# A change to a kernel

A Trainium2 kernel in Tile. Each change is traced through the code before it is run; then its result is given, and at the end why.

## The inputs

From the reference program:

~~~python
D_MODEL = 1024
BATCH = 1
SEQ = 256
DEPTH = 2
N_A_LAYERS = DEPTH // 2
N_B_LAYERS = DEPTH - N_A_LAYERS
HEAD_DIM = 64
SB_HEADS = D_MODEL // HEAD_DIM
NSA_HEADS = D_MODEL // HEAD_DIM
NSA_KV_GROUPS = 4
NSA_HPG = NSA_HEADS // NSA_KV_GROUPS
CMP_LEN = 32
CMP_STRIDE = 16
CMP_HIDDEN = 256
SEL_LEN = 64
SEL_TOPK = 16
WINDOW = 512
D_FF = 4 * D_MODEL
ROPE_THETA = 500000.0
ROT_DIM = HEAD_DIM // 4
Q_BLOCK = 128
NORM_EPS = 1e-5
NEG = -1e30
FORCED_SCORE = 1e6
kernel_name = "yoco_stickbreaking_nsa_hybrid"
_drawn_inputs = setup_inputs
def setup_inputs(seed: int = 0) -> dict:
    key = jax.random.key(seed)
    ks = jax.random.split(key, 16)
    f32 = jnp.float32
    def w(k, shape, fan_in):
        return jax.random.normal(k, shape, f32) * fan_in ** -0.5
    x = jax.random.normal(ks[0], (BATCH, SEQ, D_MODEL), f32)
    norm_gain = 1.0 + 0.02 * jax.random.normal(ks[1], (DEPTH, 2, D_MODEL), f32)
    sb_w_qkv = w(ks[2], (N_A_LAYERS, D_MODEL, 3 * SB_HEADS * HEAD_DIM), D_MODEL)
    sb_w_o = w(ks[3], (N_A_LAYERS, SB_HEADS * HEAD_DIM, D_MODEL), SB_HEADS * HEAD_DIM)
    kv_norm = 1.0 + 0.02 * jax.random.normal(ks[4], (D_MODEL,), f32)
    nsa_w_kv = w(ks[5], (D_MODEL, 3 * 2 * NSA_KV_GROUPS * HEAD_DIM), D_MODEL)
    cmp_pos = 0.1 * jax.random.normal(ks[6], (2, CMP_LEN, HEAD_DIM), f32)
    cmp_w1 = w(ks[7], (2, CMP_LEN * HEAD_DIM, CMP_HIDDEN), CMP_LEN * HEAD_DIM)
    cmp_w2 = w(ks[8], (2, CMP_HIDDEN, HEAD_DIM), CMP_HIDDEN)
    nsa_w_q = w(ks[9], (N_B_LAYERS, D_MODEL, NSA_HEADS * HEAD_DIM + 3 * NSA_HEADS), D_MODEL)
    nsa_gate_b = 0.1 * jax.random.normal(ks[10], (N_B_LAYERS, 3 * NSA_HEADS), f32)
    nsa_w_o = w(ks[11], (N_B_LAYERS, NSA_HEADS * HEAD_DIM, D_MODEL), NSA_HEADS * HEAD_DIM)
    mlp_w1 = w(ks[12], (DEPTH, D_MODEL, D_FF), D_MODEL)
    mlp_w2 = w(ks[13], (DEPTH, D_FF, D_MODEL), D_FF)
    final_norm = 1.0 + 0.02 * jax.random.normal(ks[14], (D_MODEL,), f32)
    return {"x": x, "norm_gain": norm_gain, "sb_w_qkv": sb_w_qkv, "sb_w_o": sb_w_o,
            "kv_norm": kv_norm, "nsa_w_kv": nsa_w_kv, "cmp_pos": cmp_pos, "cmp_w1": cmp_w1,
            "cmp_w2": cmp_w2, "nsa_w_q": nsa_w_q, "nsa_gate_b": nsa_gate_b, "nsa_w_o": nsa_w_o,
            "mlp_w1": mlp_w1, "mlp_w2": mlp_w2, "final_norm": final_norm}
def setup_inputs(seed=0):
    import zlib
    import numpy as np
    out = dict(_drawn_inputs(seed))
    spreads = {}
    factors = {'kv_norm': 8.0, 'cmp_pos': 3.185, 'nsa_gate_b': 6.347, 'final_norm': 2.868}
    for name, (base, spread) in spreads.items():
        noise = np.random.default_rng([zlib.crc32(name.encode()), seed]).standard_normal(out[name].shape)
        drawn = base * np.exp(spread * noise) if base else spread * noise
        out[name] = __import__('jax').numpy.asarray(drawn.astype(out[name].dtype))
    for name, factor in factors.items():
        out[name] = (out[name] * factor).astype(out[name].dtype)
    return out
~~~

## The kernel

This version passes the check below. Parts that the changes do not touch are left out, as marked.

~~~python
import heapq
from contextlib import ExitStack
import concourse.bass as bass
import concourse.tile as tile
from concourse import mybir
from concourse._compat import with_exitstack
F32 = mybir.dt.float32
F32R = mybir.dt.float32r
BF16 = mybir.dt.bfloat16
AF = mybir.ActivationFunctionType
OP = mybir.AluOpType
AX = mybir.AxisListType
P = 128
D = 1024
T = 2
NK = D // P
NH = 16
DH = 64
NP = NH // 2
NG = 4
NC = 15
DFF = 4096
# ... lines 23 to 29 stand in the diff
GELU_C = 2.0 * 0.7978845608028654
C_ANY, C_COS, C_SIN, C_BLK, C_PW, C_ROT, C_ROS, C_CMT, C_CB, C_END = (
    0, 2, 34, 66, 74, 78, 334, 590, 846, 1102)
HW = 3 * P + 2
LAG = 200
class Order:
# ... lines 36 to 56 left out
    def run(self, until):
        while True:
# ... lines 59 to 82 left out
            if t is None or t > until:
# ... lines 84 to 89 left out
    def need(self, *chains):
        for c in chains:
            while not c.done:
                c.hurry()
                t = self.run(self.t)
                assert t is not None or c.done, "nothing left to wait for"
                if not c.done:
                    self.run(t)
            self.now = max(self.now, c.when + 20)
            self.run(self.now)
class Chain:
    def __init__(self, order, gen, rank, t):
        self.o, self.gen, self.rank, self.done, self.when = order, gen, rank, False, 0.0
        self.left, self.after, self.mine = 0, [], []
        order.at(t, self.step)
    def step(self):
        try:
            x = next(self.gen)
        except StopIteration:
            self.done, self.when = True, self.o.t
            for f in self.after:
                f()
            return
        if isinstance(x, Chain):
            if x.done:
                self.step()
            else:
                x.after.append(self.step)
# ... lines 118 to 139 left out
def hybrid_kernel(ctx, tc, x, xt, eye, gcols, gfin, wqk, wv, wo0, wkv, wvs, wq, wg, wo1, w1, w2, cw1, cw2, cpos, gate_b, consts, out):
    nc = tc.nc
    cp = ctx.enter_context(tc.tile_pool(name="cp", bufs=1))
    wp = ctx.enter_context(tc.tile_pool(name="wp", bufs=3))
    sp = ctx.enter_context(tc.tile_pool(name="sp", bufs=2))
    ps = ctx.enter_context(tc.tile_pool(name="ps", bufs=1, space=bass.MemoryType.PSUM))
    ctx.enter_context(tc.manual_schedule())
    o = Order()
    def go(gen, rank=1, lag=LAG):
        return Chain(o, gen, rank, o.now + lag)
# ... lines 150 to 152 left out
    def slot(i, shape, dt, name):
        return cp.tile(shape, dt, tag=f"e{i}", name=name, bufs=1)
    def wide_slot(i, shape, dt, name):
        return cp.tile(shape, dt, tag=f"x{i}", name=name, bufs=1)
    def B(i, name, dt=F32):
        return ps.tile([P, 512], dt, tag=f"b{i}", name=name, bufs=1)
    H = 1024
# ... lines 160 to 162 left out
    def feed(src, n, kind="w", parts=1, cuts=1, own=False, only=None):
        loads.append((src, n, cuts, own))
        return item(kind, only or n, [len(loads) - 1], parts)
    def item(kind, n, ls, parts=1):
        items.append((kind, n, ls, parts, len(home)))
        home.extend([len(items) - 1] * parts)
        return len(items) - 1
    def feed2(src, kind="w"):
        return [feed(src[:, h * H:(h + 1) * H], H, kind) for h in range(2)]
    i_v0 = [feed(wv[:, n * 512:(n + 1) * 512], 512, parts=2, cuts=2 - n, own=True) for n in range(2)]
    i_v = [feed(wv[:, k * D:(k + 1) * D], D, parts=1 + (k < 4), cuts=1 + (k == 1), own=True) for k in range(1, NK)]
    i_qk = [feed2(wqk[p]) for p in range(NP)]
    i_o0 = [[feed2(wo0[n, i]) for n in range(2)] for i in range(2)]
    def feed_mlp(layer):
        first = [[feed(w1[layer, c][:, h * H:(h + 1) * H], H) for c in range(2)] for h in range(2)]
        wa, wb = [[first[h][c] for h in range(2)] for c in range(2)], []
        def one(c, h):
            wa[c].append(feed(w1[layer, c][:, h * H:(h + 1) * H], H))
        def two(c, wide):
            s = [w2[layer, c][:, h * H:(h + 1) * H] for h in range(2)]
            fast = c in FAST[layer]
            x = feed(s[0], H, own="x" if fast else False)
            if fast:
                loads.append((s[1], H, 1, "y"))
# ... lines 187 to 191 left out
            if fast:
                b = item("b", H, ls)
                wb.append([x, y, item("a", H, ls), b])
                pairs[b] = pairs[wb[-1][2]] = x, y
            else:
                wb.append([x, feed(s[1], H)])
# ... lines 198 to 201 left out
                one(c, 1)
            two(c - 2, c >= 4)
        for c in (NFC - 2, NFC - 1):
# ... lines 205 to 225 stand in the diff
        raws, lands, gone, cur, path, extra, pool, open, four = [], [], 0, -1, 0.0, 0.0, None, False, None
    ws = Weights()
    ring = [l for l in range(len(loads)) if not loads[l][3]]
# ... lines 229 to 234 left out
    before, prior = [], []
    for i in range(len(items)):
        same = [x for x in range(i) if (items[x][0] in "ab") == (items[i][0] in "ab") and items[x][0] != "r"]
        cap = NT if items[i][0] in "ab" else NB
        before.append(same[-cap] if len(same) >= cap else -1)
        same = [x for x in range(i) if (items[x][0] in "ab") == (items[i][0] in "ab")]
# ... lines 241 to 245 left out
    def fetch():
        l = len(ws.raws)
        src, n, cuts, own = loads[l]
        if own in ("x", "y"):
            raw = ws.four[[q[own == "y"] for q in quads].index(l) % 4][:, slice(0, H) if own == "x" else slice(H, 2 * H)]
        elif own:
            raw = ws.pool.tile([P, n], F32, name=f"rv{l}", bufs=1)
        else:
            raw = wp.tile([P, H], F32, tag="raw", name="raw", bufs=NR)
# ... lines 255 to 269 left out
    def pump():
        while ws.open and len(ws.raws) < len(loads):
            l = len(ws.raws)
            if loads[l][3] == "x":
                if ws.four is None:
# ... lines 275 to 289 left out
    def whole_part(i, p):
        off = items[i][4]
        if prior[i] is not None:
            yield ws.his[prior[i]]
        ws.his[off].finish()
    def room(i, p):
        off = items[i][4]
        if p or prior[i] is not None:
            yield ws.his[off + p - 1 if p else prior[i]]
        while ws.gone <= before[i]:
            w = Waiter()
# ... lines 301 to 303 left out
    def cast(m, a, b, on="A"):
# ... lines 305 to 307 left out
    def split(i, p):
# ... lines 309 to 312 left out
        raw = ws.raws[ls[0]][:, r]
        if ws.made[i] is None:
            ws.made[i] = [wp.tile([P, H], F32R, tag=t, name=t, bufs=NB) for t in ("wh", "wl")]
        hi, lo = (x[:, r] for x in ws.made[i])
        yield cast(m, hi, raw, "D" if i == i_v0[1] and p else "A")
        ws.his[off + p].finish()
        yield {"D": (150 + 1.045 * m, lambda: nc.vector.tensor_sub(lo, raw, f32(hi)), True)}
        used(ls[0])
    def add_by_queue(to, other):
        w = Waiter()
        def issue():
# ... lines 324 to 326 left out
            o.at(max(ws.path, ws.extra) + 5800, w.finish)
        return {"G": (1300, issue, False)}, w
    def sums(i, p):
# ... lines 330 to 334 left out
        if kind == "b" and items[ix][4] in ws.early:
# ... lines 336 to 339 left out
            ready.finish()
# ... lines 341 to 343 left out
        elif kind == "b":
            op, w = add_by_queue(q[:, 3], loads[ls[0]][0][:, 512:H])
# ... lines 346 to 349 left out
            ready.finish()
# ... lines 351 to 356 left out
        if kind == "a" and items[ix][4] not in ws.early:
            op, w = add_by_queue(q[:, 0], loads[ls[1]][0][:, 512:H])
# ... lines 359 to 361 left out
        ws.made[i] = hi, lo = [ws.tp.tile([P, H], F32R, name=t, bufs=NT) for t in ("th", "tl")]
        hi2, lo2 = (t.rearrange("p (a q) -> p a q", a=2) for t in (hi, lo))
        yield cast(H, hi2, both)
        ws.his[off].finish()
        yield {"D": (150 + 1.045 * H, lambda: nc.vector.tensor_sub(lo2, both, f32(hi2)), True)}
        for l in ls:
            used(l)
    class Waiter(Chain):
        def __init__(self):
            self.done, self.when, self.after, self.rank = False, 0.0, [], 0
        def finish(self):
            self.done, self.when = True, o.t
            for f in self.after:
                f()
        def hurry(self, rank=0):
            pass
    ws.his = [Waiter() for _ in home]
    ws.waiting = []
    ws.early = [items[wb[FAST[l][0]][0]][4] for l, (wa, wb) in enumerate(i_m)]
    ws.ones = {q[0]: Waiter() for q in quads}
    def W(i, part=None):
        if i > ws.cur:
            ws.cur = i
            for q in range(i, min(i + 4, len(items))):
                for c in ws.parts[q] or ():
                    c.hurry(rank_of(q))
        while any(ws.parts[q] is None for q in range(i + 1)):
            o.run(o.run(o.t))
        for p in range(items[i][3]) if part is None else (part,):
            for q in range(items[i][4] + p + 1):
                c = ws.parts[home[q]][q - items[home[q]][4]]
                if not c.done:
                    c.hurry()
            o.need(ws.parts[i][p])
        return ws.raws[items[i][2][0]] if items[i][0] == "r" else ws.made[i]
    def gone(x):
        for i in x if isinstance(x, list) else [x]:
            assert ws.gone == i, (ws.gone, i)
            ws.gone += 1
            if items[i][0] == "r":
                used(items[i][2][0])
        now, ws.waiting = ws.waiting, []
        for w in now:
            o.at(o.now, w.finish)
# ... lines 406 to 411 left out
    def mm3(o_, a, b, first, last):
        mm(o_, a[0], b[0], first, False)
        mm(o_, a[0], b[1], False, False)
        mm(o_, a[1], b[0], False, last)
# ... lines 416 to 418 left out
    def tok(xt_, k, t):
        return xt_[0][:, k, t * P:(t + 1) * P], xt_[1][:, k, t * P:(t + 1) * P]
    def both(xt_, k):
        return xt_[0][:, k, :], xt_[1][:, k, :]
    def cut(hl, a, b):
        return hl[0][:, a:b], hl[1][:, a:b]
# ... lines 425 to 451 left out
    def xt_evac(pt, j, b, half, gi, xt_, rank=0.3):
        k = 4 * half + 2 * b + j
        g = gc[:, gi * NK + k:gi * NK + k + 1]
        def one():
            yield act(256, lambda: nc.scalar.activation(xt_[0][:, k, :], pt[b][:, j, :], AF.Copy, scale=g), 60)
            yield dve(256, lambda: nc.vector.scalar_tensor_tensor(
                xt_[1][:, k, :], pt[b][:, j, :], g, f32(xt_[0][:, k, :]), op0=OP.mult, op1=OP.subtract), 60)
        return go(one(), rank)
# ... lines 460 to 494 left out
    def mlp(layer, gi, x_, ch, pt, rs, pus, accs, extra, mid, order, ends, late, ap):
# ... lines 496 to 505 left out
        banks = {"z": pus[0][0], 1: extra[0], 2: accs[0], 3: accs[2], 4: accs[1], 5: accs[3], 6: extra[1], 7: extra[2]}
        held = []
# ... lines 508 to 517 left out
        def half(c, hT, h):
# ... lines 519 to 639 left out
        for c in range(2, NFC):
            if c == 5:
                scaled = go(scales(), 3)
# ... lines 643 to 691 left out
    def layer0(ap):
# ... lines 693 to 727 left out
        def v_proj(k):
            o.need(in_x[k])
            i = i_v[k - 1]
            for n in range(2):
                c = cut(W(i, n if k < 4 else None), n * 512, (n + 1) * 512)
                for a, b in ((0, 0), (1, 0), (0, 1)):
                    for t in range(T):
                        mm(pv[t][n], tok(xn, k, t)[a], c[b], False, k == NK - 1 and b == 1)
            gone(i)
# ... lines 737 to 778 left out
        by = ap.tile([P, T, 2], F32, name="by", bufs=1)
# ... lines 780 to 793 left out
        live = {}
# ... lines 795 to 834 left out
        def scores(g):
            zs = [[B(4 + 2 * j + hd, "z") for hd in range(2)] for j in range(2)]
            qks = []
            for j in range(2):
                qkT, ch = live.pop(("q", 2 * g + j))
                o.need(*ch)
                qks.append(qkT)
            o.tick(90)
            for j in range(2):
                for hd in range(2):
                    r = slice(hd * DH, (hd + 1) * DH)
                    mm(zs[j][hd][:, 0:256], qks[j][r, 0, P:2 * P], qks[j][r, 1, :], True, False, 2.0)
                for hd in range(2):
                    r = slice(hd * DH, (hd + 1) * DH)
                    mm(zs[j][hd][:, 256:384], qks[j][r, 0, 0:P], qks[j][r, 1, 0:P], False, True, 2.0)
                got = []
                live["e", 2 * g + j] = got, go(soft(2 * g + j, zs[j], got), 1 + 0.01 * g)
            o.tick(90)
        def turn(g, i, b):
            if i == 0:
                live["t", g] = slot(1 + g % 2, [P, 2, 2, 384], F32, "sbt"), []
            at, chains = live["t", g]
            at = at.rearrange("p j h c -> p (j h c)")
            pt = B(b, "pa")
            for c in range(4):
                j, hd, m = (4 * i + c) // 6, (4 * i + c) // 3 % 2, (4 * i + c) % 3
                got, ch = live["e", 2 * g + j]
                o.need(ch)
                p0 = hd * HW + (257, 0, P)[m]
                tr(pt[:, c * P:(c + 1) * P], got[0][:, p0:p0 + P], ident)
            into = at[:, i * 512:(i + 1) * 512]
            def gen():
                yield {"A": (590, lambda: nc.scalar.copy(into, pt), False), "D": (685, lambda: nc.vector.tensor_copy(into, pt), False)}
            chains.append(go(gen(), 0.9))
        def values(g, b):
            a, chains = live.pop(("t", g))
            o.need(*chains, *vc)
            o.tick(90)
            po = B(b, "po")
            for j in range(2):
                p = 2 * g + j
                for b in range(2):
                    for hd in range(2):
                        r = slice(hd * DH, (hd + 1) * DH)
                        cs = slice(p * P + hd * DH, p * P + (hd + 1) * DH)
# ... lines 880 to 887 left out
        for g in range(3):
            p = 2 * g + 2
            proj(p, 0, 10)
            if g:
                turn(g - 1, 0, 2)
                turn(g - 1, 1, 3)
            proj(p, 10, 16)
            if g:
                turn(g - 1, 2, 2)
            scores(g)
# ... lines 898 to 901 left out
        acc = [[B(2, "acc00"), B(3, "acc10")], [None, None]]
        out_part(oT, acc, i_o0, 0, (0, 1), oc[0:1])
        for i in range(3):
            turn(2, i, (0, 1, 7)[i])
        scores(3)
        oc[2] = values(2, 1)
        acc[1] = [B(0, "acc01"), B(1, "acc11")]
        out_part(oT, acc, i_o0, 0, (2, 3), oc[1:2])
        gone(i_o0[0][0])
        out_part(oT, acc, i_o0, 1, (0, 1, 2, 3))
        gone(i_o0[0][1])
        out_part(oT, acc, i_o0, 0, (4,), oc[2:3])
        for i in range(3):
            turn(3, i, 5 + i)
# ... lines 916 to 919 left out
        gone(i_o0[1][0])
# ... lines 921 to 926 left out
        o.need(*rs)
# ... lines 928 to 932 left out
        gone(i_o0[1][1])
        rs.append(go(res(1, 1, acc[1][1]), 0.2))
        return x1, ch, xt_banks((2, 3)), rs
    def layer1(xk, pt0, ch, ap):
# ... lines 937 to 940 left out
        cw2s = ap.tile([P, 2, 2, DH], F32, name="cw2s")
        nc.sync.dma_start(cw2s, cw2)
        wgr = slot(1, [P, NK, 48], F32, "wgr")
        nc.sync.dma_start(wgr, wg.rearrange("p (k c) -> p k c", k=NK))
        nc.sync.dma_start(cst[:, C_ROT:], consts[:, C_ROT:])
        wgs = ap.tile([P, NK, 2, DH], F32R, name="wgs")
        nc.gpsimd.memset(f32(wgs), 0.0)
        w2d = ap.tile([P, 2, 2, DH], F32, name="w2d")
# ... lines 949 to 951 left out
        nc.gpsimd.memset(kcb, 0.0)
        def small():
            yield act(384, lambda: nc.scalar.copy(wgs[:, :, 0, 0:48], wgr))
# ... lines 955 to 961 stand in the diff
        rstd = [None, None]
        rc = []
        qc = [None] * NK
        xq = x_tiles(0, "q")
        krope = [None, None]
        vsc = []
# ... lines 968 to 970 left out
        def scaled(dst, src, t, n):
            return {"A": (280 + 0.8 * n, lambda: nc.scalar.activation(dst, src, AF.Copy, scale=rstd[t]), False),
                    "D": (215 + 1.045 * n, lambda: nc.vector.tensor_scalar(dst, src, rstd[t], None, op0=OP.mult), False)}
        def key_out(t, pk):
            src = kd[:, t]
            yield scaled(src, pk.rearrange("p (m d) -> p m d", d=DH), t, 512)
# ... lines 977 to 979 left out
            s0 = sin[:, t:t + 1, 0:8].to_broadcast([P, 8, 8])
            s1 = sin[:, t:t + 1, 8:16].to_broadcast([P, 8, 8])
            yield pool(128, lambda: nc.gpsimd.tensor_mul(a, src[:, :, 0:16], c))
# ... lines 983 to 998 stand in the diff
                    rc.extend([go(rstd_of(t, rstd), 0.8) for t in range(T)])
# ... lines 1000 to 1034 stand in the diff
            o.need(smallc, *kd0c)
            pt = B(b, "ptc")
            for gp in range(2):
                for t in range(T):
                    m = c * NG + 2 * gp
                    tr(pt[:, gp * 256 + t * P:gp * 256 + (t + 1) * P],
                       kd0[:, t, m:m + 2].rearrange("p g d -> p (g d)"), ident)
            def gen():
                bs = slot((1, 0)[c], [P, 16, DH], F32, f"blk{c}")
                nc.gpsimd.memset(bs[:, :, M:DH], 0.0)
                b = bs[:, :, 0:M].rearrange("p j (g n) -> p j g n", g=NG)
                def put(g2, hf):
                    r = slice(hf * DH, (hf + 1) * DH)
                    base = pt[g2 * DH:(g2 + 1) * DH, hf:hf + 1]
                    win = bass.AP(tensor=base.tensor, offset=base.offset,
                                  ap=[list(base.ap[0]), [256, 2], [2, 16], [16, NC]])
                    pb = pos[r, c, :][:, None, :, None].to_broadcast([DH, 2, 16, NC])
                    dst = b[r, :, g2:NG:2, :].rearrange("p j g n -> p g j n")
                    return dve(480, lambda: nc.vector.tensor_tensor(dst, win, pb, op=OP.add))
                yield [put(g2, hf) for g2 in range(2) for hf in range(2)]
                blk[c] = bs
            return go(gen(), 1.2)
        def keys_tr(t, b):
            o.need(krope[t])
            pt = B(b, "ptk")
            for gg in range(2):
                for br in range(2):
                    m = br * NG + 2 * gg
                    tr(pt[:, (2 * gg + br) * P:(2 * gg + br + 1) * P], kd[:, t, m:m + 2].rearrange("p g d -> p (g d)"), ident)
            src = pt.rearrange("p (g b k) -> p g b k", g=2, b=2)
            dst = kT[:, :, :, t * P:(t + 1) * P]
            def gen():
                yield {"A": (590, lambda: nc.scalar.copy(dst, src), False), "D": (685, lambda: nc.vector.tensor_copy(dst, src), False)}
            return go(gen(), 0.9)
        def cw_proj(i):
            o.need(*gc_)
            W(i_c[0][i][0]), W(i_c[1][i][0])
            o.tick(90)
            for jj in range(8):
                j = 8 * i + jj
                for c in range(2):
                    if jj == 4:
                        W(i_c[c][i][1])
                    mm(ph[c * DH:(c + 1) * DH, 0:256], blk[c][:, j, :], W(i_c[c][i][jj // 4])[:, jj % 4 * 256:(jj % 4 + 1) * 256],
                       j == 0, j == 15, 2.0)
                if jj % 4 == 3:
                    for c in range(2):
                        gone(i_c[c][i][jj // 4])
# ... lines 1083 to 1085 left out
        def gate_proj(b):
            o.need(smallc)
            gp = B(b, "gp")
            for k in range(NK):
                o.need(qc[k])
                mm(gp, wgs[:, k].rearrange("p a c -> p (a c)"), xq[2][:, k, :, :], k == 0, k == NK - 1)
            gT = ap.tile([48, T * P], F32, name="gT")
            def gen():
                yield act(256, lambda: nc.scalar.copy(gT, gp[DH:DH + 48, 0:256]))
                yield dve(256, lambda: nc.vector.tensor_add(gT, gp[0:48, 256:512], gT))
                yield dve(256, lambda: nc.vector.tensor_add(gT, gp[0:48, 0:256], gT))
            return gT, go(gen())
        def gate_turn(gT, c, b):
            o.need(c)
            pt = B(b, "ptg")
            for t in range(T):
                tr(pt[:, t * DH:t * DH + 48], gT[:, t * P:(t + 1) * P], ident[0:48, 0:48])
            def gen():
                for t in range(T):
                    yield dve(48, lambda t=t: nc.vector.scalar_tensor_tensor(
                        gates[:, t, :], pt[:, t * DH:t * DH + 48], rstd[t], gbs, op0=OP.mult, op1=OP.add), 60)
                yield dve(96, lambda: nc.vector.tensor_scalar(gates, gates, -80.0, None, op0=OP.max))
                yield act(96, lambda: nc.scalar.activation(gates, gates, AF.Exp, scale=-1.0))
                yield dve(96, lambda: nc.vector.tensor_scalar(gates, gates, 1.0, None, op0=OP.add))
                yield dve(96, lambda: nc.vector.reciprocal(gates, gates), 450)
                yield dve(32, lambda: nc.vector.tensor_mul(
                    gany, gates[:, :, 0:16], cst[:, C_ANY:C_ANY + 2][:, :, None].to_broadcast([P, T, 16])))
            return go(gen())
        rbc_ = ap.tile([P, 2, T * P], F32, name="rbc")
        r8 = ap.tile([P, T], F32, name="r8")
        def spread(b):
            pr = B(b, "pr")
# ... lines 1118 to 1127 left out
        def q_proj(g, b, k0=0, k1=NK):
            if k0 == 0:
                qps[g] = B(b, "qp")
            qp = qps[g]
            for k in range(k0, k1):
                w = W(i_q[g][k // 4])
                for j in range(2):
                    c = k % 4 * 256 + j * P
                    o.need(qc[k])
                    mm3(qp[:, j * 256:(j + 1) * 256], cut(w, c, c + P), both(xq, k), j == 0 and k == 0, k == NK - 1)
                if k % 4 == 3:
                    gone(i_q[g][k // 4])
            if k1 < NK:
# ... lines 1141 to 1154 left out
                yield turned if g < 3 else {"D": turned["D"]}
                yield {"G": (1260, lambda: nc.gpsimd.tensor_add(m, m, s), True),
                       "D": (690, lambda: nc.vector.tensor_add(m, m, s), True)}
                qs[g] = m
            qch[g] = go(gen(), 0.8)
        qps, pvs = {}, {}
        gview = gates.rearrange("p t (c h) -> p t c h", c=3)
        pes, pTs = {}, {}
        gated = Waiter()
        def scores(p, banks):
            g, j = divmod(p, 2)
            o.need(qch[g], *kc)
            z1 = [B(banks[hd], "z1").rearrange("p (b k) -> p b k", b=2) for hd in range(2)]
            z0 = [B(banks[2 + hd], "z0")[:, 0:256].rearrange("p (b k) -> p b k", b=2) for hd in range(2)]
            x = qs[g]
            o.tick(90)
            for hd in range(2):
                r = slice(hd * DH, (hd + 1) * DH)
                mm(z1[hd], x[r, j, P:2 * P], kT[r, p // 4, :, :], True, True, 2.0)
            for hd in range(2):
                r = slice(hd * DH, (hd + 1) * DH)
# ... lines 1176 to 1180 left out
            def ex(hd, t, b):
                if t:
                    d, z, i = pe[:, hd, b * 256:(b + 1) * 256], z1[hd][:, b, :], 4 + 2 * hd + b
                else:
                    d, z, i = pe[:, hd, 512 + b * P:512 + (b + 1) * P], z0[hd][:, b, :], 2 * hd + b
                n = P * (t + 1)
                return [dve(n, lambda: nc.vector.tensor_tensor_reduce(
                    d, z, causal[:, P - t * P:2 * P], -1.0, 3e38, OP.add, OP.min, accum_out=nm[:, i:i + 1]), 100),
                    act(n, lambda: nc.scalar.activation(
                        d, d, AF.Exp, bias=nm[:, i:i + 1], scale=-1.0, accum_out=rs[:, t, hd, b:b + 1]), 150)]
            def unit(hd, t):
                (m0, e0), (m1, e1) = [ex(hd, t, b) for b in range(2)]
                yield m0
                yield [m1, e0]
                yield e1
            uc = [go(unit(hd, t), 1 + 0.01 * p) for t in (1, 0) for hd in range(2)]
            def scale():
                for c in uc:
                    yield c
                yield gated
                h = 2 * p
                yield dve(8, lambda: nc.vector.reciprocal(rs, rs), 20)
                yield dve(8, lambda: nc.vector.tensor_mul(
# ... lines 1204 to 1214 left out
            pes[p] = pe, [go(scale(), 1 + 0.01 * p)]
        def turn(p, i, bank):
            pe, c = pes[p]
            o.need(*c)
            if not i:
# ... lines 1220 to 1226 stand in the diff
            if True:
                pt = B(bank, "ptp")
                for a in range(4):
                    hd, b, m = (4 * i + a) // 6, (4 * i + a) // 3 % 2, (4 * i + a) % 3
# ... lines 1231 to 1239 left out
        def values(g, b):
            o.need(*vsc, *pcc[g // 2])
            po = B(b, "po")
            o.tick(90)
            for j in range(2):
                p = 2 * g + j
                pT, cs = pTs.pop(p)
                o.need(*cs)
                for b in range(2):
                    for t in range(T):
                        for hd in range(2):
                            q = (slice(0, 256), slice(256, 384))[t]
                            mm(po[hd * DH:(hd + 1) * DH, j * 256 + t * P:(j + 1) * 256], vs[t][:, b, (2 * (g // 2) + hd) * DH:(2 * (g // 2) + hd + 1) * DH],
                               pT[:, hd, b, q], j == 0 and b == 0 and t == 0, False, 2.0)
                for hd in range(2):
                    h = 2 * p + hd
                    mm(po[hd * DH:(hd + 1) * DH, j * 256:(j + 1) * 256], vcb[:, h // 8, h % 8, :], pcT[:, h // 8, :],
# ... lines 1257 to 1259 left out
        def gelu():
            hx = sp.tile([P, 256], F32, name="hx", tag="y")
            hu = sp.tile([P, 256], F32, name="hu", tag="y")
            yield act(256, lambda: nc.scalar.activation(hu, ph[:, 0:256], AF.Square))
            yield [act(256, lambda: nc.scalar.copy(hx, ph[:, 0:256])),
# ... lines 1265 to 1271 left out
            cmp["hu"] = hu
        def cmp_turn(b):
            o.need(hc)
            pt = B(b, "pht")
            for e in range(2):
                tr(pt[:, e * P:(e + 1) * P], cmp["hu"][:, e * P:(e + 1) * P], ident)
            hidT = ap.tile([P, 2, 2, M], F32, name="hidT")
            hv = sp.tile([P, 2, 2, 4, 2 * NC], F32, name="hv", tag="y")
            def gen():
                yield act(240, lambda: nc.scalar.copy(
                    hidT, pt[:, 0:256].rearrange("p (e c m) -> p c e m", e=2, c=2)[:, :, :, 0:M]))
                yield pool(480, lambda: nc.gpsimd.tensor_copy(
                    hv.rearrange("p e f r x -> p (e f) r x"),
                    hidT[:, 1].rearrange("p e (f x) -> p (e f) x", f=2)[:, :, None, :].to_broadcast([P, 4, 4, 2 * NC])))
            cmp["T"] = hidT, hv
            return go(gen())
        def cmp_keys(b):
            o.need(cmp["tc"])
            hidT, hv = cmp["T"]
            pc = B(b, "pkc")
            for e in range(2):
                mm(pc[:, 0:M], w2d[:, e].rearrange("p a d -> p (a d)"), hidT[:, 0, e, :], e == 0, e == 1, 4.0)
            def keys():
                yield [dve(60, lambda hf=hf: nc.vector.tensor_scalar(
                    kcb[hf * DH:(hf + 1) * DH, :, hf * NC:(hf + 1) * NC],
                    pc[hf * DH:(hf + 1) * DH, 0:M].rearrange("p (g n) -> p g n", g=NG)[:, hf:NG:2, :], 1.0, None, op0=OP.mult))
                    for hf in range(2)]
            return go(keys(), 0.1)
        def cmp_vals(pv):
            hidT, hv = cmp["T"]
            for f in range(2):
                for e in range(2):
                    mm(pv[0:8 * NC, f * DH:(f + 1) * DH], hv[:, e, f].rearrange("p r x -> p (r x)"), cw2s[:, 1, e, :],
                       f == 0 and e == 0, e == 1, 4.0)
            def vals():
                for f in range(2):
                    yield dve(512, lambda f=f: nc.vector.tensor_tensor(
                        vcb[:, f], pv[0:8 * NC, f * DH:(f + 1) * DH][:, None, :].to_broadcast([8 * NC, 8, DH]),
                        cst[0:8 * NC, C_BLK:C_BLK + 8][:, :, None].to_broadcast([8 * NC, 8, DH]), op=OP.mult))
            pcc[0].append(go(vals(), 1.25))
            pcc[1].append(pcc[0][-1])
        def cmp_scores(f, b):
            o.need(cmp["kc"], qch[2 * f], qch[2 * f + 1])
            pc = B(b, "psc")
# ... lines 1316 to 1323 left out
            return sc, go(gen(), R_SCT)
        def cmp_soft(f, sc, c, b):
            o.need(c)
            pt = B(b, "psct")
            if not f:
                cmp_vals(pt[:, 256:512])
            for t in range(T):
                tr(pt[:, t * P:(t + 1) * P], sc[:, t * P:(t + 1) * P], ident)
            def gen():
                v4 = pt[:, 0:256].rearrange("p (i c) -> p i c", i=8)[:, :, 0:30].rearrange("p i (h n) -> p i h n", h=2)
                mx = ap.tile([P, 8, 2], F32, name="cmx")
                yield dve(240, lambda: nc.vector.tensor_reduce(mx, v4, axis=AX.X, op=OP.max))
                e = ap.tile([P, T, 8, NC], F32, name="ce")
                e4 = e.rearrange("p t (i h) n -> p (t i) h n", h=2)
                yield dve(240, lambda: nc.vector.tensor_tensor(e4, v4, mx[:, :, :, None].to_broadcast([P, 8, 2, NC]), op=OP.subtract))
                yield [act(120, lambda t=t: nc.scalar.activation(e[:, t], e[:, t], AF.Exp, scale=r8[:, t:t + 1]), 60) for t in range(T)]
                sm = ap.tile([P, T, 8], F32, name="csm")
                yield dve(240, lambda: nc.vector.tensor_reduce(sm, e, axis=AX.X, op=OP.add))
                yield dve(16, lambda: nc.vector.reciprocal(sm, sm), 40)
                yield dve(16, lambda: nc.vector.tensor_mul(sm, sm, gany[:, :, 8 * f:8 * f + 8]))
                yield dve(240, lambda: nc.vector.tensor_tensor(e, e, sm[:, :, :, None].to_broadcast([P, T, 8, NC]), op=OP.mult), 0, True)
                cmp["e", f] = e
            return go(gen(), R_SOFT)
        def cmp_probs(f, c, b):
            o.need(c)
            pt = B(b, "pct")
            e = cmp["e", f]
            for t in range(T):
                tr(pt[0:8 * NC, t * P:(t + 1) * P], e[:, t].rearrange("p h n -> p (h n)"), ident)
            def gen():
                yield act(256, lambda: nc.scalar.copy(pcT[:, f, :], pt[0:8 * NC, 0:256]))
            return go(gen())
        Z = (4, 5, 6, 3)
        vcb = ap.tile([8 * NC, 2, 8, DH], F32, name="vcb")
        pcT = ap.tile([8 * NC, 2, T * P], F32, name="pcT")
        cmp = {}
        gc_ = [None, None]
# ... lines 1361 to 1411 stand in the diff
        turn(3, 0, 2)
        turn(3, 1, 1)
        q_proj(3, 7, 4, NK)
        turn(3, 2, 2)
        oT = o_tiles(0)
        oc = [None] * NG
        oc[0] = values(0, 0)
        cmp["s1"] = cmp_scores(1, 7)
        scores(5, Z)
        acc = [[B(0, "acc00"), B(1, "acc10")], [None, None]]
        turn(4, 0, 2)
        part(0, 0)
        cmp["s1"] = cmp_soft(1, *cmp["s1"], 7)
        turn(4, 1, 2)
        part(0, 1)
        turn(4, 2, 2)
        oc[1] = values(1, 7)
        scores(6, Z)
        pcc[1].append(cmp_probs(1, cmp["s1"], 2))
        turn(5, 0, 7)
        turn(5, 1, 2)
        part(0, 2)
        turn(5, 2, 7)
        oc[2] = values(2, 2)
        scores(7, Z)
        part(0, 3)
        gone(i_o1[0][0])
        turn(6, 0, 7)
        part(0, 4)
        part(0, 5)
        turn(6, 1, 2)
        turn(6, 2, 7)
        acc[1] = [B(4, "acc01"), B(5, "acc11")]
        part(1, 0, 1, 2, 3)
        gone(i_o1[0][1])
        turn(7, 0, 2)
        turn(7, 1, 7)
        part(1, 4)
        turn(7, 2, 3)
# ... lines 1451 to 1453 left out
        gone(i_o1[1][0])
# ... lines 1455 to 1459 left out
        o.need(*rs)
# ... lines 1461 to 1465 left out
        gone(i_o1[1][1])
# ... lines 1467 to 1473 left out
    def to_nsa(i, t, n, q, c):
# ... lines 1475 to 1477 left out
        if i == 2:
            nxt["x"] = x_tiles(1, "k")
            nxt["pt"] = xt_banks((4, 5))
            o.need(*nxt[0], *nxt[1])
# ... lines 1482 to 1488 left out
    def closing():
        fin["gf"] = gf = slot(0, [P, D], F32, "gf")
# ... lines 1491 to 1495 left out
    def finish(i, t, n, q, c):
# ... lines 1497 to 1508 left out
        def quarter(half, r, late):
            r = slice(half.start + r.start, half.start + r.stop)
# ... lines 1511 to 1513 left out
            else:
                nc.scalar.activation(y[:, r], y[:, r], AF.Copy, scale=part)
                if r.start > half.start:
                    nc.scalar.dma_start(out[t * P:(t + 1) * P, half], y[:, half])
# ... lines 1518 to 1551 left out
    scoped(mlp, "m1", 1, 3, x1, ch, pt, rs, ((2, 3), (6, 7)), (0, 1, 4, 5), (2, 3, 6), finish, ((0, 0), (0, 1), (1, 1), (1, 0)), ends, closing)
    o.need(*last[0], *last[1])
def _constants():
    import numpy as np
    c = np.zeros((P, C_END), np.float32)
    i = np.arange(P)
    inv = np.float32(500000.0) ** (-np.arange(8, dtype=np.float32) * np.float32(2.0) / np.float32(16))
    for t in range(T):
        tt = t * P + i
        end = np.arange(NC) * 16 + 31
        ok = end[None, :] <= tt[:, None]
        c[:, C_ANY + t] = ok.any(axis=1)
        ang = tt.astype(np.float32)[:, None] * inv[None, :].astype(np.float32)
        cs, sn = np.cos(ang), np.sin(ang)
        c[:, C_COS + 16 * t:C_COS + 16 * t + 16] = np.concatenate([cs, cs], 1)
        c[:, C_SIN + 16 * t:C_SIN + 16 * t + 16] = np.concatenate([-sn, sn], 1)
    c[0:8 * NC, C_BLK:C_BLK + 8] = (np.arange(8 * NC)[:, None] // NC == np.arange(8)[None, :])
    q = np.arange(T * P)
    d = i % DH
    ang = q.astype(np.float32)[None, :] * inv[d % 8].astype(np.float32)[:, None]
    rot = (d < 16)[:, None]
    c[:, C_ROT:C_ROT + T * P] = 0.125 * np.where(rot, np.cos(ang), 1.0)
    c[:, C_ROS:C_ROS + T * P] = 0.125 * np.where(rot, np.where((d < 8)[:, None], -np.sin(ang), np.sin(ang)), 0.0)
    n = i % 32
    late = (n % NC * 16 + 31)[:, None] > q[None, :]
    c[:, C_CMT:C_CMT + T * P] = np.where((n < 2 * NC)[:, None] & late, NEG, 0.0)
    c[:, C_CB:C_CB + P] = np.where(i[None, :] <= i[:, None], 0.0, NEG)
    c[:, C_PW] = -0.5
    return c
def _layout(inp):
    import numpy as np
    a = {k: np.asarray(v) for k, v in inp.items()}
    def cont(v):
        return np.ascontiguousarray(v)
    def blocks(w, nk, cw):
        k, n = w.shape
        return cont(w.reshape(k // (nk * P), nk, P, n // cw, cw).transpose(3, 0, 2, 1, 4)
                    .reshape(n // cw, k // (nk * P), P, nk * cw))
    def first(w):
        w = blocks(w, 8, 256)[:, 0].reshape(NFC, P, NK, 2, P)
        return np.concatenate([w[:2].reshape(2, P, -1), w[2:].transpose(0, 1, 3, 2, 4).reshape(NFC - 2, P, -1)])
    def second(w):
        w = w.reshape(NFC, 2, P, 2, 512)
        return cont(np.stack([w[:, 0, :, 0], w[:, 1, :, 1], w[:, 1, :, 0], w[:, 0, :, 1]], 2).reshape(NFC, P, -1))
    qkv = a["sb_w_qkv"][0]
    qk = qkv[:, :2 * D].reshape(D, 2, NP, P).transpose(0, 2, 1, 3).reshape(D, 2 * D)
    wq = a["nsa_w_q"][0]
    wkv = a["nsa_w_kv"]
    h = np.array([8 * (p // 4) + 4 * hd + p % 4 for p in range(NP) for hd in range(2)])
    hd = (h[:, None] * DH + np.arange(DH)[None, :]).reshape(-1)
    hg = (np.arange(3)[:, None] * NH + h[None, :]).reshape(-1)
    f = {
        "x": cont(a["x"][0]),
        "xt": cont(np.concatenate([a["norm_gain"].reshape(4, D)[0].reshape(NK, P).T, np.zeros((P, DH - NK), np.float32), a["x"][0].T.reshape(NK, P, T * P).transpose(1, 0, 2).reshape(P, NK * T * P)], 1)),
        "eye": np.eye(P, dtype=np.float32),
        "gcols": cont(np.concatenate([a["norm_gain"].reshape(4, D), a["kv_norm"][None], a["final_norm"][None]], 0)
                      .reshape(NGN, NK, P).transpose(2, 0, 1).reshape(P, NGN * NK)),
        "gfin": cont(a["final_norm"][None]),
        "wqk": cont(blocks(qk, 8, 256)[:, 0].reshape(NP, P, NK, 2, P).transpose(0, 1, 3, 2, 4).reshape(NP, P, -1)),
# ... lines 1611 to 1617 stand in the diff
        "w1": np.stack([first(a["mlp_w1"][i]) for i in range(2)]),
        "w2": np.stack([second(a["mlp_w2"][i]) for i in range(2)]),
        "cw1": np.stack([blocks(a["cmp_w1"][i], 8, 256)[0] for i in range(2)]),
        "cw2": cont(a["cmp_w2"].reshape(2, 2, P, DH).transpose(2, 0, 1, 3)),
        "cpos": cont(a["cmp_pos"].reshape(2, 16, 2, DH).transpose(2, 3, 0, 1).reshape(P, 2, 16)),
# ... lines 1623 to 1641 left out
~~~

## The check

Each version is built for the chip and then run in the instruction-level simulator with its race detector on. The run must end, and the outputs must be finite and agree with the reference within bounds. A version can fail by a data race, a semaphore race, a deadlock, NaN or inf, wrong values, a read of memory that it has not written, or a refusal by the build. The simulator fills memory that was never written with NaN and refuses most reads of bytes that still belong to an earlier tile. Tile gives a tile its slot at its first write; tiles of one tag take their slots in the order in which the code first writes them, while other ready work may be reordered; a deadlock over slots is found when the kernel is built. The race detector takes semaphore waits and drains, with what follows from them, as order. Queue order serves between TensorE's matmuls and transposes, except in the row-tile case below; on another engine it does not order a compute instruction's write after an earlier compute instruction's read, whatever the distance. It also counts as data races, when nothing orders them, two engines on one PSUM bank and 32-partition quadrant, reads included; two matmuls from different row tiles of one tiling mode into one bank and quadrant; and two Pool instructions in which different Q7 cores both read or both write the same 16 partitions, the cores being counted from each operand's start partition. A wait on an engine's compute instruction covers its earlier compute instructions. Most reads of SBUF or PSUM bytes last written under another tensor's name are refused, padding included.

## Change 1, to the kernel above

~~~diff
--- before.py
+++ after.py
@@ -23,7 +23,7 @@
 NFC = 16
 NGN = 6
 EVAC = (0,)
-R_GELU, R_SCT, R_SOFT = 0.7, 0.85, 0.9
+R_GELU, R_SCT, R_SOFT, R_XQ = 0.7, 0.85, 0.9, 1.0
 FAST = (tuple(range(2, 14)),) * 2
 EPS = 1e-5
 NEG = -1e30
@@ -205,21 +205,30 @@
             two(c, False)
         return wa, wb
     i_m = [feed_mlp(0)]
-    i_kv = [[feed2(wkv[n, i]) for i in range(2)] for n in range(2)]
+    i_kv = [None, None]
     i_c = [[[], []], [[], []]]
-    i_vs, i_q = [], []
+    i_vs, i_q = [], [None] * NG
+    def feed_kv(n):
+        i_kv[n] = [feed2(wkv[n, i]) for i in range(2)]
+    def feed_q(g):
+        i_q[g] = feed2(wq[g])
+    def feed_v():
+        for i in range(2):
+            i_vs.extend(feed2(wvs[i]))
     def feed_cw(i):
         for h in range(2):
             for c in range(2):
                 i_c[c][i].append(feed(cw1[c, i][:, h * H:(h + 1) * H], H, "r"))
-    i_q.append(feed2(wq[0]))
+    feed_kv(1)
+    feed_q(0)
+    feed_kv(0)
+    feed_q(1)
+    i_q[2] = [feed(wq[2][:, 0:H], H)]
     feed_cw(0)
-    i_q.append(feed2(wq[1]))
+    i_q[2].append(feed(wq[2][:, H:], H))
     feed_cw(1)
-    i_vs.append(feed2(wvs[0]))
-    i_q.append(feed2(wq[2]))
-    i_vs.append(feed2(wvs[1]))
-    i_q.append(feed2(wq[3]))
+    feed_v()
+    feed_q(3)
     i_o1 = [[feed2(wo1[n, i]) for n in range(2)] for i in range(2)]
     i_m.append(feed_mlp(1))
     class Weights:
@@ -955,7 +964,7 @@
             yield dve(384, lambda: nc.vector.tensor_sub(wgs[:, :, 1, 0:48], wgr, f32(wgs[:, :, 0, 0:48])), port=True)
             yield pool(128, lambda: nc.gpsimd.tensor_copy(causal[:, P:2 * P], cst[:, C_CB:C_CB + P]))
             yield pool(256, lambda: nc.gpsimd.tensor_copy(w2d, cw2s[:, 0, :, None, :].to_broadcast([P, 2, 2, DH])))
-        smallc = go(small(), 3, 6000)
+        smallc = go(small(), 1.5, 6000)
         kd0 = slot(0, [P, T, 2 * NG, DH], F32, "kd0")
         kd = slot(2, [P, T, 2 * NG, DH], F32, "kd")
         vs = [ap.tile([P, 2, 256], F32, name=f"vs{t}") for t in range(T)]
@@ -983,16 +992,17 @@
             yield pool(64, lambda: nc.gpsimd.tensor_mul(b[:, :, 0:8], src[:, :, 8:16], s0))
             yield pool(64, lambda: nc.gpsimd.tensor_mul(b[:, :, 8:16], src[:, :, 0:8], s1))
             yield pool(128, lambda: nc.gpsimd.tensor_add(src[:, :, 0:16], a, b), 60)
-        def value_out(br, t, pk):
-            yield scaled(vs[t][:, br, :], pk[:, t * 256:(t + 1) * 256], t, 256)
+        def value_out(t):
+            yield scaled(vs[t].rearrange("p b c -> p (b c)"), pvs[t], t, 512)
         def first_out(t, pk):
             yield scaled(kd0[:, t], pk.rearrange("p (m d) -> p m d", d=DH), t, 512)
-        def kv_proj(n, banks, mid=None):
-            pk = [B(b, "pk") for b in banks]
-            for k in range(NK):
-                if k == 4 and mid is not None:
-                    mid()
-                if n == 0 and k == 2:
+        pks = {}
+        def kv_proj(n, banks, k0, k1):
+            if k0 == 0:
+                pks[n] = [B(b, "pk") for b in banks]
+            pk = pks[n]
+            for k in range(k0, k1):
+                if n == 1 and k == 2:
                     o.need(*nxt[2], *nxt[3])
                     pt1 = xt_banks((6, 7))
                     ch.extend(xt_turn(pt1, 1, 4, xk))
@@ -1000,35 +1010,33 @@
                     for half in range(2):
                         for b in range(2):
                             for j in range(2):
-                                qc[4 * half + 2 * b + j] = xt_evac((pt0, pt1)[half], j, b, half, 2, xq, 2.5)
+                                qc[4 * half + 2 * b + j] = xt_evac((pt0, pt1)[half], j, b, half, 2, xq, R_XQ)
                 w = W(i_kv[n][k // 4][k % 4 // 2])
-                if n == 0:
+                if n == 1:
                     o.need(ch[k])
                 for t in range(T):
                     mm3(pk[t], tok(xk, k, t), cut(w, k % 2 * 512, (k % 2 + 1) * 512), k == 0, k == NK - 1)
                 if k % 2:
                     gone(i_kv[n][k // 4][k % 4 // 2])
+            if k1 < NK:
+                return
             o.need(*rc)
             for t in range(T):
                 if n == 0:
                     kd0c.append(go(first_out(t, pk[t])))
                 else:
                     krope[t] = go(key_out(t, pk[t]), 0.9)
-        def v_proj(br, b, k0, k1):
-            if k0 == 0:
-                pvs[br] = B(b, "pk")
-            pk = pvs[br]
+        def v_proj(k0, k1):
+            for t in range(T if k0 == 0 else 0):
+                pvs[t] = B((1, 7)[t], "pk")
             for k in range(k0, k1):
-                w, c = W(i_vs[br][k // 4]), k % 4 * 256
+                w, c = W(i_vs[k // 2]), k % 2 * 512
                 for t in range(T):
-                    mm3(pk[:, t * 256:(t + 1) * 256], tok(xk, k, t), cut(w, c, c + 256),
-                        k == 0 and t == 0, k == NK - 1)
-                if k % 4 == 3:
-                    gone(i_vs[br][k // 4])
-            if k1 < NK:
-                return
-            for t in range(T):
-                vsc.append(go(value_out(br, t, pk), 1.1))
+                    mm3(pvs[t], tok(xk, k, t), cut(w, c, c + 512), k == 0, k == NK - 1)
+                if k % 2:
+                    gone(i_vs[k // 2])
+            if k1 == NK:
+                vsc.extend(go(value_out(t), 1.1) for t in range(T))
         M = NG * NC
         blk = [None, None]
         def gather_tr(c, b):
@@ -1220,7 +1228,7 @@
                 if p % 4 == 3:
                     pT = wide_slot(1, [P, 2, 2, 384], F32, "pT")
                 else:
-                    pT = slot((1, 0, 2)[p % 4], [P, 2, 2, 384], F32, "pT")
+                    pT = slot((2, 1, 0)[p % 4], [P, 2, 2, 384], F32, "pT")
                 pTs[p] = pT, []
             pT, cs = pTs[p]
             flat = pT.rearrange("p h b c -> p (h b c)")
@@ -1361,51 +1369,50 @@
         qch, kc, pcc = [None] * NG, [], [[], []]
         def part(n, *ks):
             out_part(oT, acc, i_o1, n, ks, [oc[k // 2] for k in ks])
-        kv_proj(0, (0, 1))
-        def gathers():
-            gc_[0] = gather_tr(0, 4)
-            gc_[1] = gather_tr(1, 5)
-        kv_proj(1, (2, 3), gathers)
         def tables():
             yield {"A": (2700, lambda: nc.scalar.preload_act_table_set("natural_log_exp_and_others"), False)}
+        kv_proj(1, (0, 1), 0, NK)
         go(tables(), 1)
         rbc = spread(4)
         kT = ap.tile([P, 2, 2, T * P], F32, name="kT")
         q_proj(0, 7)
-        gT = gate_proj(1)
+        kv_proj(0, (0, 1), 0, 4)
         for t in range(T):
-            kc.append(keys_tr(t, 2 + t))
-        ph = B(0, "ph")
+            kc.append(keys_tr(t, 2 + 4 * t))
+        gT = gate_proj(2)
+        kv_proj(0, (0, 1), 4, 6)
+        scores(0, Z)
+        gate_turn(*gT, 2).after.append(gated.finish)
+        kv_proj(0, (0, 1), 6, NK)
+        q_proj(1, 7, 0, 4)
+        scores(1, Z)
+        gc_[0] = gather_tr(0, 2)
+        gc_[1] = gather_tr(1, 0)
+        q_proj(1, 7, 4, NK)
+        turn(0, 0, 1)
+        turn(0, 1, 0)
+        q_proj(2, 7, 0, 4)
+        turn(0, 2, 2)
+        scores(2, Z)
+        ph = B(1, "ph")
         cw_proj(0)
-        gate_turn(*gT, 2).after.append(gated.finish)
-        scores(0, Z)
-        q_proj(1, 7)
+        q_proj(2, 7, 4, NK)
         cw_proj(1)
+        turn(1, 0, 2)
+        turn(1, 1, 0)
+        turn(1, 2, 2)
         hc = go(gelu(), R_GELU)
-        scores(1, Z)
-        v_proj(0, 1, 0, 4)
-        turn(0, 0, 2)
-        turn(0, 1, 0)
-        v_proj(0, 1, 4, NK)
-        turn(0, 2, 2)
-        q_proj(2, 7, 0, 2)
+        scores(3, Z)
+        v_proj(0, 4)
         cmp["tc"] = cmp_turn(0)
-        scores(2, Z)
-        q_proj(2, 7, 2, 4)
+        turn(2, 0, 2)
+        turn(2, 1, 2)
+        v_proj(4, 6)
         cmp["kc"] = cmp_keys(0)
-        q_proj(2, 7, 4, 5)
-        turn(1, 0, 2)
-        turn(1, 1, 1)
-        q_proj(2, 7, 5, NK)
-        turn(1, 2, 2)
+        turn(2, 2, 2)
+        v_proj(6, NK)
         cmp["s0"] = cmp_scores(0, 0)
-        scores(3, Z)
-        v_proj(1, 1, 0, 4)
         cmp["s0"] = cmp_soft(0, *cmp["s0"], 0)
-        turn(2, 0, 2)
-        turn(2, 1, 7)
-        v_proj(1, 1, 4, NK)
-        turn(2, 2, 2)
         scores(4, Z)
         q_proj(3, 7, 0, 4)
         pcc[0].append(cmp_probs(0, cmp["s0"], 0))
@@ -1611,7 +1618,7 @@
         "wv": blocks(qkv[:, 2 * D:], 8, D)[0, 0],
         "wo0": blocks(a["sb_w_o"][0], 4, 512),
         "wkv": blocks(np.concatenate([wkv[:, :512], wkv[:, 512:768], wkv[:, 1024:1280]], 1), 4, 512),
-        "wvs": blocks(np.concatenate([wkv[:, 768:1024], wkv[:, 1280:]], 1), 8, 256)[:, 0],
+        "wvs": blocks(np.concatenate([wkv[:, 768:1024], wkv[:, 1280:]], 1), 4, 512)[0],
         "wq": blocks(wq[:, hd], 8, 256)[:, 0],
         "wg": blocks(wq[:, D:][:, hg], 8, 48)[0, 0],
         "wo1": blocks(a["nsa_w_o"][0][hd], 4, 512),
~~~

### Trace

1. The hunks, in order.
   - Constants: adds `R_XQ = 1.0`.
   - Feed list: `i_kv[1]`, `i_q[0]`, `i_kv[0]`, `i_q[1]`, `i_q[2][0]`, cw 0, `i_q[2][1]`, cw 1, four V items, `i_q[3]`.
   - `smallc` rank goes from 3 to 1.5.
   - `value_out`, `kv_proj` and `v_proj`: `kv_proj` is resumable by k, `n == 1` now does the first-pass work, and V uses two banks, 1 and 7, at width 512.
   - `turn`: pT tags become e2, e1, e0 for p%4 = 0, 1, 2.
   - Layer-1 sequence: new order of calls and banks.
   - `wvs` host layout: `blocks(..., 4, 512)[0]`.

2. Does `assert ws.gone == i` hold under the new use order? `kv_proj(1, ..., 0, NK)` retires `[0][0], [0][1], [1][0], [1][1]` at k = 1, 3, 5, 7. Then `q_proj(0,7)` retires two. `kv_proj(0)` retires two for 0..4, one for 4..6 and one for 6..8. `q_proj(1)` retires one after k=3 and one after k=7. `q_proj(2,7,0,4)` retires `i_q[2][0]`. `cw_proj(0)` retires c0h0 and c1h0 at jj=3, then c0h1 and c1h1 at jj=7, which is the `feed_cw` order (h outer, c inner). `q_proj(2,7,4,NK)` retires `i_q[2][1]`, and `cw_proj(1)` four more. `v_proj(0,4)`, `(4,6)`, `(6,NK)` retire V items 0,1, then 2, then 3. `q_proj(3)` and `i_o1` follow. Every index matches.

3. Do V's layout and slices agree? The host matrix is 1024 x 512. `blocks` with nk=4, cw=512 gives (1, 2, 128, 2048), and `[0]` gives (2, 128, 2048), the same shape as the old `[:,0]` result. `feed2(wvs[i])` cuts 1024 columns, that is two k of 512. In the code `W(i_vs[k // 2]), k % 2 * 512` takes k=0 at item 0 offset 0, k=5 at item 2 offset 512, k=7 at item 3 offset 512. Columns 0..255 are the 768:1024 part and 256..511 the 1280: part, so the flattening `"p b c -> p (b c)"` puts them in `vs[t][:, 0]` and `[:, 1]` as `values` reads them. Both sides of `scaled` are [128, 512].

4. Accumulation of V: `mm3(pvs[t], ..., k == 0, k == NK - 1)` gives each t its own bank, and only the first product clears. 512 fp32 fill exactly one 2 KiB bank, the output limit the Trainium skill's PSUM page states. The zero region of t=0 is bank 1 and that of t=1 is bank 7, so neither clears the other. Resuming keeps `pvs[t]`, since allocation happens only with `k0 == 0`. The same holds for `pks[n]`.

5. Is anything read before the reordered producer? `ch[k]` is needed when n == 1, the first user of xk. At k=2 it builds pt1, extends `ch` for k = 4..7, and sets `qc`, before `q_proj(0,7)` needs `qc[k]`. `o.need(*rc)` ends `kv_proj(1)`, before `spread(4)`. `kv_proj(0)` then finds xk made. `keys_tr` needs `krope[t]`, set at the end of `kv_proj(1)`. `gather_tr` needs `kd0c`, filled at the end of `kv_proj(0, ..., 6, NK)`, which comes before both gathers.

6. `causal`, `wgs` and the gates: `gate_proj(2)` executes `o.need(smallc)` before `scores(0, Z)`, so `causal` and `wgs` are issued first. `scale()` yields `gated`, finished by `gate_turn(...).after`, which is called before `turn(0, 0, 1)` asks for the chain. `scores(0)` does not itself need `gated`, so no circle arises. `gany` comes from the same gate chain, well before `cmp_soft(0)`.

7. Tag e2: kd, then pT0. kd's last readers are the transposes in `keys_tr(0)` and `keys_tr(1)`, issued before `turn(0,0)`. pT0 is popped by `values(0,0)`, and pT4 first appears in `turn(4,0,2)` after it.

8. Tag e1: wgr, blk0, pT1, pT5. wgr is read in `small()`, and `gather_tr` needs `smallc` before its generator writes blk0. blk0's last readers are in `cw_proj(1)`, and `turn(1, 0, 2)` follows that. Would the old mapping (e1 for p=0) have blocked? Yes: `turn(0,0,1)` now stands before `cw_proj(0)`; the new (2, 1, 0) removes that circle. pT5 follows `values(0,0)`.

9. Tag e0: kd0, blk1, pT2, pT6. All kd0 transposes (c=0 and c=1) are issued before the generator of c=1 writes blk1. pT2 starts at `turn(2,0,2)`, after `cw_proj(1)`. pT6 starts after `values(1,7)`. pT3 and pT7 in x1 are likewise separated by `values(1,7)`. The pe allocation is in lines left out; the order scores 0, 1, turn 0, scores 2, turn 1, scores 3, turn 2, scores 4 is that of the earlier sequence, so its demand of two live tiles is unchanged.

10. Banks. b0: pk, gather 1, `turn(0,1)`, `turn(1,1)`, then the cmp steps, each needing its predecessor. b1: pk, `turn(0,0)`, ph, pvs[0], `turn(3,1)`. b7: pt1, qp0, qp1, qp2, pvs[1], qp3. b6: pt1, `keys_tr(1)`, z0. No tile is written again after its successor's call: ph's last matmul is in `cw_proj(1)`, before `v_proj(0,4)`; qp2 ends at `q_proj(2,7,4,NK)`, before pvs[1] begins.

11. Can a successor's write be issued before the previous tile's reader? `turn(2, 0, 2)` is followed at once by `turn(2, 1, 2)`; the evacuation is `cs.append(go(gen(), 0.9))`, and no printed `need` on it stands between. Also `v_proj(0, 4)` writes b1 while `gelu` may still be queued. If the reader comes later in the trace, PE waits on ACT or DVE for the slot. The reader depends only on transposes already issued, so the waiting PE instruction is not among its inputs. A circle would need an instruction ahead of the reader on ACT or DVE that depends on a PE instruction after the blocked one; the printed chains are queued after their PE producers and none shows this. The bodies of `tr` and of the scheduler are left out, so this is not fully closed.

12. Correction of scope for step 11: a late reader would be a slot-order question, not a race, because release of the old tile covers all its accessors and Tile makes the semaphores. Two engines on one bank stay ordered through that release.

13. Two column tiles in one bank: ph's writes to partitions 0..63 and 64..127 lie in different quadrants, so each `j == 0` clears only its own. Only the bank number changed. New operands on GpSimd: none, so no PSUM access by it is added. SBUF growth: `vs` is unchanged and no tile is added.

14. Weighing. Weight order, slot order, layout and accumulation all close by count. The riskiest new access is the first transpose of `turn(2, 1, 2)` into bank 2 behind an evacuation that may not be issued; it rests on the tile release and on the reader's sole dependence on the earlier transposes. A slot deadlock at build would be the likeliest failure. The forecast is that the version passes.

Verdict before the run: it passes the check (chance of passing: 75 in 100).

### Result

The version deadlocked.

~~~text
DeadlockException: Deadlock detected!
Tile raw_3900 (needed by I-3901, InstDMACopy from kernel.py::268) is waiting for a slot of tag 'raw' (without tag= or offset=, a tile's tag is its name) of pool 'wp' (bufs=6); all of that tag's slots are held by raw_3659, raw_3702, raw_3720, raw_3738, raw_3756, raw_3790.
Tile pct_3844 (needed by I-3845, InstMatmult from kernel.py::426) is waiting for a slot of tag 'b0' of pool 'ps' (bufs=1); all of that tag's slots are held by psct_3772.
If the tiles on a line above must be live at the same time, raise bufs= for their tag or give some of them another tag.
  line 1645, in kernel: with _tile.TileContext(nc) as tc:
~~~

## Trying a fix

On the message's second line, pct_3844 is the bank-0 tile of `cmp_probs(0, cmp["s0"], 0)`, and psct_3772 is the tile of `cmp_soft(0, ..., 0)`. `cmp_probs` executes `o.need(c)` for the soft chain, so its `mx` and `e4` reads are issued. The other readers of psct are the two multiplies of `vals()`, queued at rank 1.25 and needed by nobody before `values(0, 0)`. The change removed `turn(2, ...)` and half of V's projection between the two calls, so pct is traced first. Likely a DVE copy of later transposes then stands before `vals()`: PE waits for DVE and DVE for PE. The first line's raw_3900, with six raws held, is likely the stalled consumers' result. The repair must issue `vals()` before pct's first write. `pcc[f]` already holds that chain for both f, so the need inside `cmp_probs` covers both calls without moving a bank.

~~~diff
--- before.py
+++ after.py
@@ -1354,5 +1354,5 @@
             return go(gen(), R_SOFT)
         def cmp_probs(f, c, b):
-            o.need(c)
+            o.need(c, *pcc[f])
             pt = B(b, "pct")
             e = cmp["e", f]
~~~

Both reads by `vals()` now precede the first write of pct, and their inputs are matmuls already issued, so the need adds no circle. The PE order up to pct was reached before. Later reuses remain unproved: `turn(3, 1, 1)` takes bank 1 after pvs[0], whose `value_out` ranks 1.1, and `values(1, 7)` takes bank 7 after the second soft tile. The shifted queue order could expose either, but no bank or tile is added, so a pass is likelier. Chance of passing: 76 in 100.

The patched version passed the check.

The run confirms that with `vals()` needed before pct's first write the build ends and the check passes; a chip was not tried. The patch cures the fault for the check, giving up only the freedom to postpone `vals()` past those transposes. Which DVE work closed the circle rested on left-out lines and stays unproven. "must issue `vals()`" is too strong, since the message also names another tag as a way out and no other repair was run. "half of V's projection" is wrong: `v_proj(1, 1, 4, NK)` was half of one branch, a quarter of V.

## Why change 1 failed

The rule, from the code and the message, is that a single-slot bank is freed only after all accessors of its tile, so a reader in a chain that nobody needs yet still holds it. Before the change, three turns and the end of a V projection also stood between `cmp_soft` and `cmp_probs`, and that distance likely let `vals()` be issued in time.

On a chip. The build stops while the instructions are being ordered, so no program exists and nothing reaches a chip.

The trace in hindsight. Step 10 closed bank 0 with "then the cmp steps, each needing its predecessor". That followed the returned chains only. `cmp_soft` returns `go(gen(), R_SOFT)`, while the chain started by `cmp_vals(pt[:, 256:512])` goes into `pcc` alone. Listing every reader of the tile against `o.need(c)` would have shown the gap.

Step 11 asked the right general question but tested it only on `turn(2, 1, 2)` and on `gelu` before `v_proj(0, 4)`. It left the point not fully closed, yet saw no circle because "the printed chains are queued after their PE producers". That says nothing about DVE work ahead of a late reader that waits for later PE work.

Step 14 ranked a slot deadlock as the likeliest failure but let slot order close by count, and it put the risk in bank 2 instead of bank 0. The patched version passed with step 11's two cases left as they were.

To carry over. When calls that reuse a single-slot tag are reordered or moved closer together, list every reader of the old tile, including those in chains stored elsewhere than in the returned one. Check that each is issued before the new tile's first write, or that neither it nor anything queued ahead of it waits for that write or for work behind it; a need on its chain makes the first sure.
